# A change to a kernel

A Trainium2 kernel in raw Bass. Each change is traced through the code before it is run; then its result is given, and at the end why.

## The inputs

From the reference program:

~~~python
D_MODEL = 1024
BATCH = 1
SEQ = 256
DEPTH = 2
HEAD_DIM = 64
ROPE_THETA = 500000.0
ROPE_DIM = HEAD_DIM // 4
NORM_EPS = 1e-6
Q_BLOCK = 128
NEG = -1e30
D_FF = 4 * D_MODEL
A_HEADS = 4
A_NOPE = HEAD_DIM - ROPE_DIM
A_VDIM = HEAD_DIM
A_KV_RANK = 128
IDX_HEADS = 4
IDX_DIM = 32
IDX_ROPE = IDX_DIM // 4
DSA_TOPK = 256
B_WIDTH = 256
S5_GROUP = 16
S5_GROUPS = B_WIDTH // S5_GROUP
S5_STATE = 64
S5_DT_MIN = 1e-3
S5_DT_MAX = 1e-1
C_HEADS = 8
C_KV_HEADS = 2
C_GROUP = C_HEADS // C_KV_HEADS
CMP_BLOCK = 32
CMP_STRIDE = 16
SEL_BLOCK = 64
SEL_TOPN = 16
SEL_FORCE = 1e9
WINDOW = 512
D_MIX = A_HEADS * A_VDIM + B_WIDTH + C_HEADS * HEAD_DIM
IN_SIZES = (
    A_HEADS * HEAD_DIM,
    A_KV_RANK,
    ROPE_DIM,
    IDX_HEADS * IDX_DIM,
    IDX_DIM,
    IDX_HEADS,
    B_WIDTH,
    C_HEADS * HEAD_DIM,
    6 * C_KV_HEADS * HEAD_DIM,
    3 * C_HEADS,
)
N_IN = sum(IN_SIZES)
kernel_name = "hybrid_dsa_s5_nsa_parallel_heads"
~~~

The reference program's inputs, by name, type and shape:

~~~text
x: float32 [1, 256, 1024]
positions: int32 [1, 256]
ln1_g: float32 [2, 1024]
w_in: float32 [2, 1024, 2124]
kv_norm_g: float32 [2, 128]
w_uk: float32 [2, 128, 4, 48]
w_uv: float32 [2, 128, 4, 64]
s5_lambda_re: float32 [2, 16, 64]
s5_lambda_im: float32 [2, 16, 64]
s5_log_step: float32 [2, 16]
s5_b_re: float32 [2, 16, 64, 16]
s5_b_im: float32 [2, 16, 64, 16]
s5_c_re: float32 [2, 16, 16, 64]
s5_c_im: float32 [2, 16, 16, 64]
s5_d: float32 [2, 16, 16]
s5_glu_w: float32 [2, 256, 256]
s5_glu_b: float32 [2, 256]
cmp_pos_k: float32 [2, 32, 64]
cmp_pos_v: float32 [2, 32, 64]
cmp_k_w1: float32 [2, 2048, 64]
cmp_k_w2: float32 [2, 64, 64]
cmp_v_w1: float32 [2, 2048, 64]
cmp_v_w2: float32 [2, 64, 64]
gain_a: float32 [2, 256]
gain_b: float32 [2, 256]
gain_c: float32 [2, 512]
w_out: float32 [2, 1024, 1024]
ln2_g: float32 [2, 1024]
w_up: float32 [2, 1024, 4096]
w_down: float32 [2, 4096, 1024]
final_g: float32 [1024]
~~~

## The kernel

This version passes the check below. Parts that the changes do not touch are left out, as marked.

~~~python
from contextlib import ExitStack
import numpy as np
import concourse.bass as bass
from concourse import mybir
F32 = mybir.dt.float32
F32R = mybir.dt.float32r
I32 = mybir.dt.int32
ALU = mybir.AluOpType
ACT = mybir.ActivationFunctionType
AX = mybir.AxisListType
PART = 128
D_MODEL = 1024
SEQ = 256
DEPTH = 2
TT = SEQ // PART
KB = D_MODEL // PART
D_FF = 4 * D_MODEL
EPS = 1e-6
NEG = -1e30
HD = 64
# ... lines 21 to 50 left out
RING = 4
PIECE = 1024
TILES = [(O_CQ - 512, 512), (0, O_CQ - 512), (O_CQ, 512), (O_KC, 512), (O_KC + 512, N_IN - O_KC - 512)]
P_IN = 4 * len(TILES)
P_OUT = 8
CHUNK = 512
CHUNKS = D_FF // CHUNK
PIECES = P_IN + P_OUT + 8 * CHUNKS
P_UP0 = P_IN + P_OUT
assert PIECES % RING == 0 and DEPTH == 2
TWO_LOADS = (P_IN + 1, P_IN + 2, P_IN + 4, P_IN + 5)
def up_at(c):
    return P_UP0 + (8 * c - 4 if c else 0)
def down_at(c):
    return P_UP0 + min(8 * c + 8, 8 * CHUNKS - 4)
def landed(n):
    return 16 * sum(2 if i in TWO_LOADS else 1 for i in range(n % RING, n + 1, RING))
def width(n):
    return 2 * TILES[n // 4][1] if n < P_IN else PIECE
N_B, N_PARAMS = 2, 8
# ... lines 71 to 77 left out
    def __init__(self, sem, per, seed=0):
        self.sem, self.per, self.seed, self.made = sem, per, seed, 0
    def by(self, ins, n=1):
        ins.then_inc(self.sem, n)
        self.made += n
        return ins
    def at(self, layer, k):
        return layer * self.per + (self.seed + k)
class Steps:
    def __init__(self, eng, sem):
        self.eng, self.sem, self.n = eng, sem, 0
    def __call__(self, ins, wait=True):
# ... lines 90 to 95 left out
def trunk(nc, x_in, positions, ln1_g, w_in, kv_norm_g, w_uk, w_uv, s5_lambda_re, s5_lambda_im,
# ... lines 97 to 100 left out
    with ctx:
        def sb(name, shape, dt=F32):
            return ctx.enter_context(nc.sbuf_tensor(name, shape, dt))
        def sig(name, per, seed=0):
            return Signal(ctx.enter_context(nc.semaphore(name)), per, seed)
        with ExitStack() as split:
            h_hi, h_lo, z_hi, z_lo = (split.enter_context(nc.sbuf_tensor(name, shape, F32R)) for name, shape in (
                ("h_hi", [PART, KB, SEQ]), ("h_lo", [PART, KB, SEQ]),
# ... lines 109 to 125 left out
        raw = sb("raw", [PART, RING, PIECE])
        w_hi = sb("w_hi", [PART, RING, PIECE], F32R)
        w_lo = sb("w_lo", [PART, RING, PIECE], F32R)
# ... lines 129 to 132 left out
        o_sq = projf[:, 0:KB * SEQ].rearrange("p (k t) -> p k t", k=KB)
        ident = sb("ident", [PART, PART])
# ... lines 135 to 154 left out
        vcol = sb("vcol", [PART, DEPTH, 85])
        g1, g2, gm = (vcol[:, :, a:a + KB] for a in (0, 24, 40))
# ... lines 157 to 159 left out
        vrow_a = proj[0:40, 1, 0:DEPTH * PART].rearrange("p (l n) -> p l n", l=DEPTH)
        vrow_b = proj[0:45, 1, DEPTH * PART:2 * DEPTH * PART].rearrange("p (l n) -> p l n", l=DEPTH)
        step_rows = proj[32:40, 1, 2 * DEPTH * PART:2 * DEPTH * PART + 2 * DEPTH].rearrange("p (l g) -> p l g", l=DEPTH)
# ... lines 163 to 176 left out
        ct = sb("ct", [PART, DEPTH, 2, PAIRS, 16])
# ... lines 178 to 189 left out
        rg = sb("rg", [PART, 6])
# ... lines 191 to 230 left out
        rk_hbm = [nc.dram_tensor(f"rk_hbm{i}", (16, S5_G, PART), F32).ap() for i in range(DEPTH)]
        pb = [ctx.enter_context(nc.psum_tensor(f"pb{i}", [PART, 512], F32)) for i in range(8)]
        x_loaded = [sig(f"x_loaded{b}", 0) for b in range(4)]
# ... lines 234 to 237 left out
        first, params = sig("first", 0), sig("params", 0)
        rows_a, rows_b, step_row, step_put = sig("rows_a", 0), sig("rows_b", 0), sig("step_row", 0), sig("step_put", 0)
        vec_ps, vec_sb = sig("vec_ps", 0), sig("vec_sb", 0)
        raw_in = [sig(f"raw_in{i}", landed(PIECES - RING + i)) for i in range(RING)]
        hi_made = sig("hi_made", PIECES)
        lo_made = sig("lo_made", PIECES, RING)
        used = sig("used", PIECES, RING)
        x_new = sig("x_new", 16, 3)
        xT_ps = sig("xT_ps", 8)
        h_hi_made = sig("h_hi_made", 24)
        h_lo_made = sig("h_lo_made", 24)
# ... lines 249 to 253 left out
        craw_in = [sig(f"craw_in{i}", 0) for i in range(DEPTH)]
# ... lines 255 to 265 left out
        uc_in = [sig(f"uc_in{i}", 0) for i in range(DEPTH)]
# ... lines 267 to 276 left out
        rk_out = [sig(f"rk_out{i}", 0) for i in range(DEPTH)]
        tk_in = [sig(f"tk_in{i}", 0) for i in range(DEPTH)]
# ... lines 279 to 334 left out
        osq = sig("osq", 4)
        o_added = sig("o_added", 2)
        st_ps = sig("st_ps", 2)
        c_open = sig("c_open", 4)
        relu_sb = sig("relu_sb", CHUNKS)
# ... lines 340 to 346 stand in the diff
        fin_x = sig("fin_x", 0)
        stored = sig("stored", 0)
        v_steps = ctx.enter_context(nc.semaphore("v_steps"))
        a_steps = ctx.enter_context(nc.semaphore("a_steps"))
        p_steps = ctx.enter_context(nc.semaphore("p_steps"))
# ... lines 352 to 354 left out
        def load_b(eng, lyr, s):
            for i, bsrc in enumerate((s5_b_re, s5_b_im)):
                eng.dma_start(braw[:, i], bsrc[lyr].rearrange("(j g) p h -> (g p) j h", g=2)).then_inc(s.sem, 16)
        def load_c(eng, lyr):
            for i, csrc in enumerate((s5_c_re, s5_c_im)):
                for d in range(2):
                    eng.dma_start(craw[:, i, :, d, :], csrc[lyr].rearrange("(a g) h p -> (g h) a p", a=2))\
                        .then_inc(craw_in[lyr].sem, 16)
        def input_rows(eng, lyr, tiles=range(TT)):
            for t in tiles:
                for q in range(4):
                    eng.dma_start(uc[32 * q + 16 * t:32 * q + 16 * t + 16],
                                  proj[:, t, O_U + 64 * q:O_U + 64 * q + 64]).then_inc(uc_in[lyr].sem, 16)
        def lag_rows(eng, lyr):
            for j in range(2):
                eng.dma_start(rk_hbm[lyr][:, 8 * j:8 * j + 8, :].rearrange("i g n -> g i n"),
                              rk[:, j, :]).then_inc(rk_out[lyr].sem, 16)
            eng.wait_ge(rk_out[lyr].sem, 32)
            for s in range(CQ):
                eng.dma_start(tk[16 * s:16 * s + 16, :, s:CQ, :].rearrange("p g s o -> p g (s o)"),
                              rk_hbm[lyr][:, :, 0:PART - 16 * s]).then_inc(tk_in[lyr].sem, 16)
        def load_params(eng, lyr, s, parts=("rows", "k", "v")):
            loads = []
            def ld(dst, src):
                loads.append(eng.dma_start(dst, src).then_inc(s.sem, 16))
            if "rows" in parts:
                ld(ukv[:, 0:192], w_uk[lyr].rearrange("r h n -> r (h n)"))
                ld(ukv[:, 192:448], w_uv[lyr].rearrange("r h n -> r (h n)"))
                ld(glw[:], s5_glu_w[lyr].rearrange("(k p) n -> p k n", p=PART))
            for i, (a, b) in enumerate(((cmp_k_w1, cmp_k_w2), (cmp_v_w1, cmp_v_w2))):
                if "kv"[i] in parts:
                    ld(w1[:, i], a[lyr].rearrange("(q p) e -> p q e", p=PART))
                    for d in range(2 - i):
                        ld((w2d if i == 0 else w2)[HD * i:HD * i + HD, HD * d:HD * d + HD], b[lyr])
# ... lines 389 to 399 stand in the diff
            return src[:, (k % 2) * SEQ:(k % 2 + 1) * SEQ]
        ctx.enter_context(nc.allow_non_contiguous_dma(reason="vectors of parameters, one element a partition"))
        RK_BANK = (7, 0)
        block = ctx.enter_context(nc.Block())
        @block.sync
        def _(sp):
# ... lines 406 to 411 left out
            def first_pieces(lyr, before):
                c0, w = TILES[0]
                for q in range(RING):
                    before(q)
                    raw_in[q].by(sp.dma_start(raw[:, q, 0:2 * w].rearrange("p (k n) -> p k n", k=2),
                                              w_in[lyr].rearrange("(k p) n -> p k n", p=PART)
# ... lines 418 to 430 left out
            for L in range(DEPTH):
                def piece(n, dst, src):
                    sp.wait_ge(lo_made.sem, lo_made.at(L, n + 1 - RING))
                    raw_in[n % RING].by(sp.dma_start(dst, src), 16)
                w_l = w_in[L].rearrange("(k p) n -> p k n", p=PART)
                n = RING
                for c0, w in TILES[1:]:
                    for q in range(4):
                        piece(n, raw[:, n % RING, 0:2 * w].rearrange("p (k n) -> p k n", k=2),
# ... lines 440 to 443 left out
                for half, _, qs, _ in OUT:
                    for q in qs:
                        dst = raw[:, n % RING, :].rearrange("p (k n) -> p k n", k=2)
                        if q < 2:
                            piece(n, dst, wo_l[:, 2 * q:2 * q + 2, half * 512:half * 512 + 512])
                        else:
                            for g in range(C_KV):
                                piece(n, dst[HD * g:HD * g + HD], wo_c[:, g, 2 * q - 4:2 * q - 2, half * 512:half * 512 + 512])
# ... lines 452 to 459 left out
                                    sp.dma_start(ytok[:, t, 64 * g:64 * g + 64],
                                                 yc[32 * g + 16 * t:32 * g + 16 * t + 16].rearrange("p (s n) -> p s n", s=CQ))\
                                        .then_inc(yt_in.sem, 16)
                up_l = w_up[L].rearrange("(k p) n -> p k n", p=PART)
# ... lines 464 to 471 stand in the diff
                up(0)
                for c in range(1, CHUNKS):
                    up(c)
                    down(c - 1)
                    if L == DEPTH - 1 and c == 1:
                        sp.dma_start(fg, final_g.rearrange("(o d) -> o d", o=1).to_broadcast([PART, D_MODEL])).then_inc(fg_in.sem, 16)
                down(CHUNKS - 1)
                if L < DEPTH - 1:
                    first_pieces(L + 1, lambda q: sp.wait_ge(lo_made.sem, lo_made.at(L, PIECES + q + 1 - RING)))
# ... lines 481 to 485 left out
        def _(pool):
            step = Steps(pool, p_steps)
            step(pool.memset(ident[:], 0.0))
            def select(t, pattern, op, fill, base, mul):
                step(pool.affine_select(out=t, in_=t, compare_op=op, fill=fill, base=base,
                                        pattern=pattern, channel_multiplier=mul))
            ident_made.by(pool.affine_select(out=ident[:], in_=ident[:], compare_op=ALU.not_equal, fill=1.0, base=0,
# ... lines 493 to 637 left out
            for L in range(DEPTH):
# ... lines 639 to 650 left out
                def lo_out(n):
                    pool.wait_ge(lo_made.sem, lo_made.at(L, n))
                    pool.wait_ge(hi_made.sem, hi_made.at(L, n + 1))
                    lo_made.by(pool.tensor_tensor(w_lo[:, n % RING, :], raw[:, n % RING, :],
                                                  w_hi[:, n % RING, :].bitcast(F32), ALU.subtract))
                for p in range(UNITS):
# ... lines 657 to 659 left out
                    for m in range(2):
                        i = 2 * (p % 2) + m
                        for t, (a, b) in enumerate(((0, PART), (PART, 384))):
# ... lines 663 to 669 left out
                    if p == 5:
                        pool.wait_ge(a_flag.sem, a_flag.at(L, 1))
                        select(abias[:, 0:PART], [[-1, PART]], ALU.is_ge, NEG, 0, 1)
                        abias_sb.by(pool.affine_select(out=abias[:, 256:384], in_=abias[:, 256:384], compare_op=ALU.is_ge,
                                                       fill=NEG, base=0, pattern=[[-1, PART]], channel_multiplier=1))
# ... lines 675 to 679 left out
                step(add_squares(slice(4, 6), slice(6, 8)))
# ... lines 681 to 683 left out
                rstd(L, 3, rg[:, 2:6], stat[:, 6:10], 1.0)
                rstd(L, 4, rg[:, 0:2], stat[:, 4:6], 1.0)
                rstd(L, 5, r2[:], stat[:, 10:12], D_MODEL)
                if L < DEPTH - 1:
                    pool.wait_ge(h_lo_made.sem, h_lo_made.at(L, 24))
                    pool.wait_ge(h_hi_made.sem, h_hi_made.at(L, 24))
                    load_b(pool, L + 1, first)
                    load_params(pool, L + 1, params)
# ... lines 692 to 698 left out
                if L < DEPTH - 1:
# ... lines 700 to 707 left out
        def _(act):
# ... lines 709 to 717 left out
            def h_parts(L, stage, gains, ks=range(KB)):
                for k in ks:
                    act.wait_ge(xT_ps.sem, xT_ps.at(L, (4 if stage == 2 else 0) + k // 2 + 1))
                    h_hi_made.by(act.activation(h_hi[:, k, :], xT_rows(k, stage),
                                                ACT.Copy, scale=gains[:, k:k + 1]))
            def hi(L, n):
                act.wait_ge(raw_in[n % RING].sem, raw_in[n % RING].at(L, landed(n)))
                act.wait_ge(used.sem, used.at(L, n + 1 - RING))
                hi_made.by(act.activation(w_hi[:, n % RING, 0:width(n)], raw[:, n % RING, 0:width(n)], ACT.Copy))
# ... lines 727 to 732 left out
            for b in range(4):
                cols = slice(b * SEQ, (b + 1) * SEQ)
                act.dma_start(x[:, :, cols], x_in.rearrange("o (t p) d -> p (o t) d", p=PART)[:, :, cols])\
                    .then_inc(x_loaded[b].sem, 16)
# ... lines 737 to 739 left out
            def vectors(i, src, a, b):
                act.wait_ge(vec_ps.sem, i)
                vec_sb.by(act.activation(vcol[:, :, a:b], src[:, 0:DEPTH * (b - a)].rearrange("p (l n) -> p l n", l=DEPTH),
# ... lines 743 to 745 left out
            for L in range(DEPTH):
                if L == 0:
                    step_s5.by(act.activation(sp[:, 0, :], lam[2][:, 0], ACT.Exp))
                for n in range(4):
                    if L == 0:
                        h_parts(L, 0, g1[:, L], (2 * n, 2 * n + 1))
                    hi(L, n)
# ... lines 753 to 760 stand in the diff
                        for i in range(2):
                            m = act.activation(
                                ct[64 * g:64 * g + 64, lyr, i].rearrange("p (a j) h -> p a j h", a=2),
                                pb[bank][64 * g:64 * g + 64, i * SEQ:(i + 1) * SEQ]
                                .rearrange("p (a j g h) -> p g a j h", a=2, j=4, g=2)[:, g], ACT.Copy, scale=1.0 - 2 * i)
# ... lines 766 to 783 left out
                def tile_out(i):
                    c0, w = TILES[i]
                    act.wait_ge(used.sem, used.at(L, 4 * i + 4))
                    for t in range(TT):
                        src = pb[4 + 2 * (i % 2) + t][:, 0:w]
                        dst = proj[:, t, c0:c0 + w]
                        if c0 == O_CQ:
                            src = src.rearrange("p (g j d) -> p g j d", g=2, d=HD)
                            dst = dst.rearrange("p (j g d) -> p g j d", g=2, d=HD)
                        m = act.activation(dst, src, ACT.Copy, scale=r1[:, t:t + 1])
# ... lines 794 to 831 left out
                def s5_tables():
                    act.wait_ge(sw_ps.sem, sw_ps.at(L, 1))
                    for i, b in enumerate((1, 2, 3, 0)):
# ... lines 835 to 909 left out
                def split(first, count):
                    for k in K_ORDER[first:first + count]:
# ... lines 912 to 916 left out
                    for k in K_ORDER[first:first + count]:
                        h_hi_made.by(act.activation(h_hi[:, k, :], out_rows(k), ACT.Copy, scale=gm[:, L, k:k + 1]))
                D = int(L == 0)
                for p in range(UNITS + 2):
                    if p < UNITS:
# ... lines 922 to 924 left out
                        for m in range(2):
                            i = 2 * (p % 2) + m
                            for t, (a, b) in enumerate(((0, PART), (PART, 384))):
# ... lines 928 to 954 left out
                    if p == 4 and L < DEPTH - 1:
# ... lines 956 to 991 left out
                split(6, 2)
                for n in range(24, P_UP0 + 4):
                    if n in (25, 27):
                        i = (n - 25) // 2
# ... lines 996 to 1003 stand in the diff
                    act.wait_ge(used.sem, used.at(L, up_at(c) + 4))
                    for i in range(2):
                        m = act.activation(z_relu[:, i * 512:(i + 1) * 512], pb[2 * par + i][:], ACT.Relu)
                        if i == 0:
# ... lines 1008 to 1018 left out
                for c in range(2, CHUNKS):
                    if L < DEPTH - 1 and c == 2:
                        s5_exp(L + 1)
                    if L < DEPTH - 1 and c == 3:
# ... lines 1023 to 1027 left out
                for n in range(down_at(CHUNKS - 1), PIECES):
                    hi(L, n)
            for t in range(TT):
                for half in range(2):
                    act.wait_ge(x_new.sem, x_new.at(DEPTH - 1, 12 + 2 * t + half + 1))
# ... lines 1033 to 1038 left out
        def _(dve):
# ... lines 1040 to 1045 left out
            def stt(o, a, s, b, op0, op1):
                return dve.scalar_tensor_tensor(out=o, in0=a, scalar=s, in1=b, op0=op0, op1=op1)
            dve.memset(nmx[:], 0.0).then_inc(lo_made.sem, RING)
# ... lines 1049 to 1055 left out
            step_put.by(dve.tensor_copy(vrow_a[32:40].rearrange("p l (g n) -> p l g n", g=2),
                                        step_rows.unsqueeze(3).to_broadcast([8, DEPTH, 2, HD])))
# ... lines 1058 to 1074 left out
            def turn():
                step.all()
                dve.wait_ge(ident_made.sem, 1)
                step(dve.tensor_reduce(m16[:], ident[:].rearrange("p (g o) -> p o g", g=8), AX.X, ALU.add))
# ... lines 1079 to 1095 left out
                A, B = [t[:, 0:TT * heads * m].rearrange("p (t h m) -> p t h m", t=TT, h=heads) for t in scratch]
                tt(A, src, c4, ALU.mult, False)
                tt(B[:, :, :, 0:n], src[:, :, :, n:m], s4[:, :, :, 0:n], ALU.mult, False)
                tt(B[:, :, :, n:m], src[:, :, :, 0:n], s4[:, :, :, n:m], ALU.mult)
                return A, B
# ... lines 1101 to 1120 stand in the diff
                    den(0)
                for n in range(4, 6):
                    lo(n)
                if L == 0:
                    turn()
                    for b in range(4):
                        dve.wait_ge(x_loaded[b].sem, 16)
                    dve.memset(cf[:], 0.0).then_inc(x_new.sem, 3)
                for n in range(6, 8):
                    lo(n)
# ... lines 1131 to 1193 left out
                def s5_lags():
# ... lines 1195 to 1197 left out
                    for j in range(2):
                        m = stt(rk[:, j, 0:16], m16[:], s5d[:, L, j:j + 1], src[:, j, 0:16], ALU.mult, ALU.add)
# ... lines 1200 to 1235 left out
                def index_sum():
                    for h in range(I_HEADS):
                        dve.wait_ge(rel_sb.sem, rel_sb.at(L, h + 1))
                        for t, (a, b) in enumerate(((0, PART), (PART, 384))):
                            if h == 0:
                                ts(isc[:, a:b], rel[:, 0, a:b], cs[:, 3, 4 * t:4 * t + 1], None, ALU.mult, wait=t == 1)
                            else:
                                step(stt(isc[:, a:b], rel[:, h, a:b], cs[:, 3, 4 * t + h:4 * t + h + 1], isc[:, a:b],
# ... lines 1244 to 1258 left out
                def y_cube():
                    dve.wait_ge(y_sq.sem, y_sq.at(L, 1))
                    y_in.by(stt(y2, yt, 1.0, pb[7][:], ALU.add, ALU.mult))
                def y_gelu():
                    dve.wait_ge(y_th.sem, y_th.at(L, 1))
                    y_g.by(stt(yc, y2, 1.0, pb[7][:], ALU.add, ALU.mult))
                def y_glu():
                    dve.wait_ge(yk_half.sem, yk_half.at(L, 1))
                    dve.wait_ge(glu_th.sem, glu_th.at(L, 1))
                    b_made.by(stt(yg, pb[7][:], 1.0, yt, ALU.add, ALU.mult))
                def c_open1():
# ... lines 1270 to 1275 left out
                    step(stt(gt[:, 2, :], gt[:, 1, :], 0.044715, gt[:, 1, :], ALU.mult, ALU.mult))
                    tanh_in.by(stt(gt[:, 1, :], gt[:, 2, :], 1.0, gt[:, 1, :], ALU.add, ALU.mult))
                def c_gelu():
                    step.all()
                    dve.wait_ge(tanh_c.sem, tanh_c.at(L, 1))
                    step(stt(gt[:, 1, :], gt[:, 2, :], 1.0, gt[:, 0, :], ALU.add, ALU.mult))
# ... lines 1282 to 1291 left out
                def c_max():
                    dve.wait_ge(cs_ps.sem, cs_ps.at(L, 1))
                    ps = pb[4][:, 0:SEQ].rearrange("p (h n) -> p h n", n=16)
                    for t in range(TT):
                        step(stt(ps[:, 8 * t:8 * t + 8], ps[:, 8 * t:8 * t + 8], HD ** -0.5,
# ... lines 1297 to 1328 left out
                else:
                    far_re()
                    lo(8)
                index_heads()
                for n in range(9 if L == 0 else 8, 20):
                    lo(n)
# ... lines 1335 to 1347 left out
                assert 8 * sum(works.count(top) for works in (*behind.values(), *between.values())) == TOPK
                for p in range(UNITS + 2):
                    if p < UNITS:
# ... lines 1351 to 1357 left out
                        for m in range(2):
                            i = 2 * (p % 2) + m
                            for t, (a, b) in enumerate(((0, PART), (PART, 384))):
# ... lines 1361 to 1366 left out
                    if 1 <= p <= UNITS:
                        v = p - 1
                        kind, br, b = pairs[v]
                        both = slice(2 * (v % 2), 2 * (v % 2) + 2)
# ... lines 1371 to 1378 left out
                        cf_sb.by(w)
                    for work in between.get(p, ()):
                        work()
                h_rest(8, gm[:, L], out_rows, K_ORDER)
                dve.wait_ge(lo_made.sem, lo_made.at(L, 24))
# ... lines 1384 to 1390 stand in the diff
                    if half in last:
                        dve.wait_ge(x_new.sem, x_new.at(L, 2 * last[half] + 2))
                    for t in range(TT):
                        dst = x[:, t, half * 512:(half + 1) * 512]
# ... lines 1395 to 1403 stand in the diff
                        dve.wait_ge(zlo_sb.sem, zlo_sb.at(L, c))
                    dve.wait_ge(relu_sb.sem, relu_sb.at(L, c + 1))
                    zsq_sb.by(dve.tensor_tensor(z_sq, z_relu, z_relu, ALU.mult))
                    dve.wait_ge(zhi_sb.sem, zhi_sb.at(L, c + 1))
                    zlo_sb.by(dve.tensor_tensor(z_lo[:, par].rearrange("p f t -> p (f t)"), z_sq,
                                                z_hi[:, par].rearrange("p f t -> p (f t)").bitcast(F32), ALU.subtract))
                for n in range(up_at(1), up_at(1) + 4):
                    lo(n)
                square(0)
                for n in range(down_at(0), down_at(0) + 4):
                    lo(n)
                square(1)
                for c in range(2, CHUNKS):
                    if L < DEPTH - 1 and c == 3:
                        den(L + 1)
                    for n in range(up_at(c), up_at(c) + 8):
                        lo(n)
                    square(c)
                for n in range(down_at(CHUNKS - 1), PIECES):
                    lo(n)
                dve.wait_ge(r_made.sem, r_made.at(L, 5))
                tt(r2[:], r2[:], r2[:], ALU.mult)
                if L < DEPTH - 1:
# ... lines 1427 to 1437 stand in the diff
                    dve.wait_ge(fg_in.sem, 16)
                for half in range(2):
                    dst = x[:, t, half * 512:(half + 1) * 512]
                    stt(dst, dst, r1[:, t:t + 1], fg[:, half * 512:(half + 1) * 512], ALU.mult, ALU.mult)\
                        .then_inc(fin_x.sem, 1)
            for t in range(TT):
                for half in range(2):
                    dve.wait_ge(tail_ps.sem, 2 * t + half + 1)
                    dst = x[:, t, half * 512:(half + 1) * 512]
                    x_new.by(stt(dst, pb[4 + 2 * t + half][:], r2[:, t:t + 1], dst, ALU.mult, ALU.add))
                    if (t, half) == (1, 0):
                        dve.wait_ge(x_new.sem, x_new.at(DEPTH - 1, 14))
                        scaled(0)
            dve.wait_ge(x_new.sem, x_new.at(DEPTH, 0))
            scaled(1)
        @block.tensor
        def _(pe):
            pe.nop().then_inc(used.sem, RING)
# ... lines 1456 to 1458 left out
            def mm3(o, lh, ll, rh, rl, start, stop):
                mm(o, lh, rh, start, False)
                mm(o, ll, rh, False, False)
                return mm(o, lh, rl, False, stop)
            def first_vectors():
                pe.wait_ge(rows_a.sem, 16 * 4)
                pe.wait_ge(step_put.sem, 1)
                for lyr in range(DEPTH):
                    m = pe.transpose(pb[6][:, lyr * 40:lyr * 40 + 40], vrow_a[:, lyr, :], ident[0:40, 0:40])
                vec_ps.by(m)
# ... lines 1469 to 1492 stand in the diff
                        if i == 0:
                            pe.wait_ge(h_lo_made.sem, h_lo_made.at(L, 2 * q + 2))
                        for kk in range(2):
                            k = 2 * q + kk
                            for t in range(TT):
                                o = pb[4 + 2 * (i % 2) + t][:, 0:w]
                                tok = slice(t * PART, (t + 1) * PART)
                                m = mm3(o, h_hi[:, k, tok], h_lo[:, k, tok], w_hi[:, n % RING, kk * w:(kk + 1) * w],
                                        w_lo[:, n % RING, kk * w:(kk + 1) * w],
                                        k == 0, k == KB - 1)
                        used.by(m)
                        for work in after.get(q, ()):
                            work()
                def c_transposed(lyr):
                    pe.wait_ge(craw_in[lyr].sem, 64)
                    for i in range(2):
                        for a in range(2):
# ... lines 1510 to 1516 stand in the diff
                        m = pe.transpose(pb[3][:, lyr * 45:lyr * 45 + 45], vrow_b[:, lyr, :], ident[0:45, 0:45])
                    vec_ps.by(m)
                def u_transposed():
                    pe.wait_ge(rel_sb.sem, rel_sb.at(L, 1))
                    pe.wait_ge(uc_sb.sem, uc_sb.at(L, 1))
                    for g in range(4):
                        m = pe.transpose(pb[0][:, g * PART:(g + 1) * PART], up_[:, g, :], ident[:])
                    u_ps.by(m)
                def s5_inputs():
                    pe.wait_ge(prep_w.sem, prep_w.at(L, 1))
                    pe.wait_ge(rel_sb.sem, rel_sb.at(L, I_HEADS))
                    for j in range(PAIRS):
                        if j == 6:
                            pe.wait_ge(u_sb.sem, u_sb.at(L, 1))
                        for i in range(2):
                            b = (1, 2, 3, 0)[j // 2]
                            m = pe.transpose(pb[b][:, (2 * (j % 2) + i) * PART:(2 * (j % 2) + i + 1) * PART],
                                             bp[:, j, i].rearrange("p s h -> p (s h)"), ident[:])
# ... lines 1535 to 1557 left out
                def turned(bank, a, srcs):
                    for src in srcs:
                        for t in range(TT):
                            m = pe.transpose(bank[:, a:a + PART], src[:, t], ident[:])
# ... lines 1562 to 1569 left out
                def index_scores():
# ... lines 1571 to 1575 left out
                    for t, (a, n) in enumerate(((0, PART), (PART, SEQ))):
                        for h in range(I_HEADS):
                            d = slice(I_DIM * h, I_DIM * h + I_DIM)
# ... lines 1579 to 1610 left out
                def next_c():
                    pe.wait_ge(cq_sb.sem, cq_sb.at(L, 2))
                    c_transposed(L + 1)
# ... lines 1614 to 1657 left out
                def s5_near():
                    pe.wait_ge(tk_in[L].sem, 16 * CQ)
                    if L < DEPTH - 1:
# ... lines 1661 to 1667 left out
                def s5_far():
                    pe.wait_ge(ez_made.sem, ez_made.at(L, 1))
                    pe.wait_ge(y_open.sem, y_open.at(L, 1))
                    for g in range(2):
                        if g:
                            pe.wait_ge(y_open.sem, y_open.at(L, 2))
                        h = slice(64 * g, 64 * g + 64)
# ... lines 1675 to 1680 left out
                def y_turned():
                    pe.wait_ge(yt_in.sem, yt_in.at(L, 16 * 8))
                    pe.wait_ge(y_g.sem, y_g.at(L, 1))
                    for k in range(2):
                        for t in range(TT):
                            m = pe.transpose(pb[7][:, k * SEQ + t * PART:k * SEQ + (t + 1) * PART],
                                             ytok[:, t, k * PART:(k + 1) * PART], ident[:])
# ... lines 1688 to 1709 left out
                def c_transpose():
                    pe.wait_ge(pc_made.sem, pc_made.at(L, 1))
                    for t in range(TT):
                        m = pe.transpose(pb[4][:, t * PART:(t + 1) * PART], pc[:, t].rearrange("p h n -> p (h n)"),
                                         ident[:])
                    pcT_ps.by(m)
                def c_values():
                    pe.wait_ge(pcT_sb.sem, pcT_sb.at(L, 1))
                    for b in (0, 2, 1, 3):
                        if b == 1:
                            pe.wait_ge(c_open.sem, c_open.at(L, 2))
                        d = slice(32 * b, 32 * b + 32)
                        c_open.by(mm(pb[5 + b // 2][:, (b % 2) * SEQ:(b % 2 + 1) * SEQ],
                                     vbd[d].rearrange("p g d -> p (g d)"), pcT[d], False, b < 3))
                def out_piece(n, half, q, banks, start, stop):
                    ready(n)
                    for kk in range(2):
                        k = 2 * q + kk
                        for t in range(TT):
                            tok = slice(t * PART, (t + 1) * PART)
                            m = mm3(pb[banks[t]][:], h_hi[:, k, tok], h_lo[:, k, tok],
                                    w_hi[:, n % RING, kk * 512:(kk + 1) * 512],
                                    w_lo[:, n % RING, kk * 512:(kk + 1) * 512],
                                    start and kk == 0, stop and kk == 1)
                    used.by(m)
                def out_first():
                    half, _, qs, banks = OUT[0]
                    pe.wait_ge(h_lo_made.sem, h_lo_made.at(L, 10))
                    out_piece(P_IN, half, qs[0], banks, True, True)
# ... lines 1739 to 1745 left out
                for p in range(UNITS + 4):
                    if p < UNITS:
# ... lines 1748 to 1759 left out
                        for t, (a, n) in enumerate(((0, PART), (PART, SEQ))):
                            for m in range(2):
                                d = slice(HD * m, HD * m + HD)
                                w = mm(pb[m][:, a:a + n], q[d, t * PART:(t + 1) * PART], k[d, 0:n], t == 0, True)
                        s_ps.by(w)
                    if 3 <= p < UNITS + 3:
# ... lines 1766 to 1772 left out
                        for m in range(2):
                            for c in range(3):
                                w = pe.transpose(pb[2 + m][:, c * PART:(c + 1) * PART],
                                                 pn[:, 2 * (v % 2) + m, c * PART:(c + 1) * PART], ident[:])
                        pT_ps.by(w)
                    if p >= 4:
# ... lines 1779 to 1783 left out
                        if v == 2:
                            pe.wait_ge(cq_sb.sem, cq_sb.at(L, 2))
                            if L < DEPTH - 1:
# ... lines 1787 to 1802 left out
                        work()
                def sums_of(groups):
                    for g in groups:
                        for t in range(TT):
                            m = mm(pb[7][:, 4 + 2 * g + t:5 + 2 * g + t], o_sq[:, 2 * g, t * PART:(t + 1) * PART],
# ... lines 1808 to 1817 stand in the diff
                        if n == P_IN + 2:
                            pe.wait_ge(o_added.sem, o_added.at(L, 1))
                            sums_of((1, 2))
                        if n == P_IN + 4:
# ... lines 1822 to 1828 stand in the diff
                    for q in range(4):
                        ready(up_at(c) + q)
# ... lines 1831 to 1843 stand in the diff
                               w_hi[:, f, half * 512:(half + 1) * 512], w_lo[:, f, half * 512:(half + 1) * 512],
                               c == 0 and f == 0, stop)
                def down(c):
                    pe.wait_ge(zlo_sb.sem, zlo_sb.at(L, c + 1))
                    for f in range(4):
                        ready(down_at(c) + f)
                        for t in range(TT):
                            for half in range(2):
                                m = down_mm(c, f, t, half, False)
                        used.by(m)
                up(0)
                for c in range(1, CHUNKS):
                    up(c)
                    down(c - 1)
                pe.wait_ge(zlo_sb.sem, zlo_sb.at(L, CHUNKS))
                if L == DEPTH - 1:
                    for t in range(TT):
                        for half in range(2):
                            for f in range(4):
                                if (t, half) == (0, 0):
                                    ready(PIECES - 4 + f)
# ... lines 1865 to 1882 stand in the diff
        "gain_c", "w_out", "ln2_g", "w_up", "w_down", "final_g"]
def kernel(**inputs):
    import concourse.bacc as bacc
    from concourse.bass_utils import run_bass_kernel_spmd
    nc = bacc.Bacc("TRN2", target_bir_lowering=False, num_devices=1)
# ... lines 1888 to 1896 left out
~~~

## The check

Each version is built for the chip and then run in the instruction-level simulator with its race detector on. The run must end, and the outputs must be finite and agree with the reference within bounds. A version can fail by a data race, a semaphore race, a deadlock, NaN or inf, wrong values, a read of memory that it has not written, or a refusal by the build. The simulator fills memory that was never written with NaN and refuses most reads of bytes that still belong to an earlier tile.

## Change 1, to the kernel above

~~~diff
--- before.py
+++ after.py
@@ -340,7 +340,8 @@
         zsq_sb = sig("zsq_sb", CHUNKS)
         zhi_sb = sig("zhi_sb", CHUNKS)
         zlo_sb = sig("zlo_sb", CHUNKS)
-        down_ps = sig("down_ps", 1)
+        out_t0 = sig("out_t0", 1)
+        down_ps, down_t0 = sig("down_ps", 1), sig("down_t0", 1)
         tail_ps = sig("tail_ps", 0)
         tail_sq = sig("tail_sq", 0)
         tail_r = sig("tail_r", 0)
@@ -389,11 +390,12 @@
         OUT = [(0, 1, (1,), (0, 1)), (0, 2, (2, 3), (2, 3)), (1, 1, (1,), (5, 6)),
                (1, 2, (2, 3), (0, 1)), (0, 0, (0,), (2, 3)), (1, 0, (0,), (5, 6))]
         OUT_DONE = [P_IN + sum(len(qs) for _, _, qs, _ in OUT[:s + 1]) for s in range(len(OUT))]
+        UP_ORDER = (2, 3, 0, 1, 4, 5, 6, 7)
         K_ORDER = (2, 3, 4, 5, 6, 7, 0, 1)
         def s5_loaded(occ):
             return (first.sem if occ else first0.sem), 16 * N_B
         def xT_rows(k, stage):
-            bank = (0, 1, 2, 3)[k // 2] if stage == 0 else (4, 7, 5, 6)[k // 2]
+            bank = (0, 1, 2, 3)[k // 2] if stage == 0 else (4, 7, 2, 3)[k // 2]
             return pb[bank][:, (k % 2) * SEQ:(k % 2 + 1) * SEQ]
         def out_rows(k):
             src = {0: pb[4], 1: yg, 2: pb[5], 3: pb[6]}[k // 2]
@@ -464,8 +466,9 @@
                 down_l = w_down[L].rearrange("(f p) n -> p f n", p=PART)
                 def up(c):
                     for q in range(4):
+                        k = UP_ORDER[2 * q] if c == 0 else 2 * q
                         piece(up_at(c) + q, raw[:, q, :].rearrange("p (k n) -> p k n", k=2),
-                              up_l[:, 2 * q:2 * q + 2, c * CHUNK:(c + 1) * CHUNK])
+                              up_l[:, k:k + 2, c * CHUNK:(c + 1) * CHUNK])
                 def down(c):
                     for q in range(4):
                         piece(down_at(c) + q, raw[:, q, :], down_l[:, c * 4 + q, :])
@@ -753,8 +756,10 @@
                     if L == 0 and n == 0:
                         act.wait_ge(lrs_s5.sem, lrs_s5.at(0, 1))
                         mag_s5.by(act.activation(sp[:, 1, :], sp[:, 21, :], ACT.Exp))
-                    if L:
+                    if L and n < 2:
                         h_parts(L, 0, g1[:, L], (2 * n, 2 * n + 1))
+                if L:
+                    h_parts(L, 0, g1[:, L], range(4, KB))
                 def c_table(lyr, bank):
                     act.wait_ge(ct_ps.sem, ct_ps.at(lyr, 1))
                     for g in range(2):
@@ -996,8 +1001,12 @@
                         act.wait_ge(st_ps.sem, st_ps.at(L, i + 1))
                         a, b = ((6, 10), (4, 6))[i]
                         sq_sum.by(act.activation(stat[:, a:b], pb[7][:, a:b], ACT.Copy))
+                    if n == P_UP0 + 3:
+                        h_parts(L, 2, g2[:, L], (2, 3))
+                        act.wait_ge(used.sem, used.at(L, P_UP0))
+                        h_parts(L, 2, g2[:, L], (0, 1))
                     hi(L, n)
-                h_parts(L, 2, g2[:, L])
+                h_parts(L, 2, g2[:, L], range(4, KB))
                 sums(L, 10, sq_sum.by)
                 def relu(c):
                     par = c % 2
@@ -1101,20 +1110,21 @@
             def heads_of(t, off, n, w):
                 return t[:, :, off:off + n * w].rearrange("p t (h w) -> p t h w", w=w)
             for L in range(DEPTH):
-                def lo(n):
-                    dve.wait_ge(hi_made.sem, hi_made.at(L, n + 1))
+                def lo(n, ahead=0):
+                    dve.wait_ge(hi_made.sem, hi_made.at(L + ahead, n + 1))
                     lo_made.by(dve.tensor_tensor(w_lo[:, n % RING, 0:width(n)], raw[:, n % RING, 0:width(n)],
                                                  w_hi[:, n % RING, 0:width(n)].bitcast(F32), ALU.subtract))
-                def h_rest(base, gains, src_of, order=range(KB), first=0, count=KB):
+                def h_rest(base, gains, src_of, order=range(KB), first=0, count=KB, ahead=0):
                     for i in range(first, first + count):
                         k = order[i]
-                        dve.wait_ge(h_hi_made.sem, h_hi_made.at(L, base + (i | 1) + 1))
+                        dve.wait_ge(h_hi_made.sem, h_hi_made.at(L + ahead, base + (i | 1) + 1))
                         h_lo_made.by(stt(h_lo[:, k, :], src_of(k), gains[:, k:k + 1],
                                          h_hi[:, k, :].bitcast(F32), ALU.mult, ALU.subtract))
                 for n in range(4):
-                    if L:
+                    if L and n:
                         lo(n)
-                    h_rest(0, g1[:, L], lambda k: xT_rows(k, 0), first=2 * n, count=2)
+                    if L == 0 or n:
+                        h_rest(0, g1[:, L], lambda k: xT_rows(k, 0), first=2 * n, count=2)
                     if L == 0:
                         lo(n)
                 if L == 0:
@@ -1384,7 +1394,7 @@
                 lo(24)
                 dve.wait_ge(r_made.sem, r_made.at(L, 3))
                 last = {}
-                for s, (half, g, _, banks) in enumerate(OUT):
+                for s, (half, g, _, banks) in enumerate(OUT[:-1]):
                     dve.wait_ge(used.sem, used.at(L, OUT_DONE[s]))
                     if g == 0:
                         dve.wait_ge(r_made.sem, r_made.at(L, 4))
@@ -1395,9 +1405,20 @@
                         x_new.by(stt(dst, pb[banks[t]][:], rg[:, 2 * g + t:2 * g + t + 1], dst,
                                      ALU.mult, ALU.add))
                     last[half] = s
-                    for n in ((25,), (26,), (27,), (28, 29), (30,), (31,))[s]:
+                    for n in ((25,), (26,), (27,), (28, 29), ())[s]:
                         lo(n)
-                h_rest(16, g2[:, L], lambda k: xT_rows(k, 2))
+                dve.wait_ge(x_new.sem, x_new.at(L, 8))
+                for t in range(TT):
+                    if t == 0:
+                        dve.wait_ge(out_t0.sem, out_t0.at(L, 1))
+                    else:
+                        dve.wait_ge(used.sem, used.at(L, P_UP0))
+                    dst = x[:, t, 512:1024]
+                    x_new.by(stt(dst, pb[5 + t][:], rg[:, t:t + 1], dst, ALU.mult, ALU.add))
+                    h_rest(16, g2[:, L], lambda k: xT_rows(k, 2), UP_ORDER, 2 * t, 2)
+                lo(30)
+                h_rest(16, g2[:, L], lambda k: xT_rows(k, 2), UP_ORDER, 4, 4)
+                lo(31)
                 def square(c):
                     par = c % 2
                     if c:
@@ -1427,11 +1448,17 @@
                     for half in range(2):
                         if half == 0:
                             dve.wait_ge(down_ps.sem, down_ps.at(L, 1))
-                        else:
-                            dve.wait_ge(used.sem, used.at(L, PIECES))
                         for t in range(TT):
+                            if (half, t) == (1, 0):
+                                dve.wait_ge(down_t0.sem, down_t0.at(L, 1))
+                            if (half, t) == (1, 1):
+                                dve.wait_ge(used.sem, used.at(L, PIECES))
                             dst = x[:, t, half * 512:(half + 1) * 512]
                             x_new.by(stt(dst, pb[4 + 2 * t + half][:], r2[:, t:t + 1], dst, ALU.mult, ALU.add))
+                            if (half, t) == (0, 1):
+                                lo(0, 1)
+                            if (half, t) == (1, 0):
+                                h_rest(0, g1[:, L + 1], lambda k: xT_rows(k, 0), first=0, count=2, ahead=1)
             def scaled(t):
                 dve.wait_ge(tail_r.sem, t + 1)
                 if t == 0:
@@ -1469,24 +1496,38 @@
             for L in range(DEPTH):
                 def ready(n):
                     pe.wait_ge(lo_made.sem, lo_made.at(L, n + 1))
-                def transpose_x(k_new, stage):
+                def x_turned(k, t, stage):
+                    return pe.transpose(xT_rows(k, stage)[:, t * PART:(t + 1) * PART],
+                                        x[:, t, k * PART:(k + 1) * PART], ident[:])
+                def transpose_first(lyr, k_new, stage):
+                    pe.wait_ge(x_new.sem, x_new.at(lyr, k_new - 2))
+                    for k in range(4):
+                        for t in range(TT):
+                            m = x_turned(k, t, stage)
+                        if k % 2:
+                            xT_ps.by(m)
+                def transpose_second(k_new, stage):
+                    for t in range(TT):
+                        pe.wait_ge(x_new.sem, x_new.at(L, k_new - 1 + t))
+                        for k in range(4, KB):
+                            m = x_turned(k, t, stage)
+                            if k % 2 and t:
+                                xT_ps.by(m)
+                if L == 0:
                     for b in range(4):
-                        if L == 0 and stage == 0:
-                            pe.wait_ge(x_loaded[b].sem, 16)
-                        elif b % 2 == 0:
-                            pe.wait_ge(x_new.sem, x_new.at(L, k_new - 2 + b))
+                        pe.wait_ge(x_loaded[b].sem, 16)
                         for k in (2 * b, 2 * b + 1):
                             for t in range(TT):
-                                m = pe.transpose(xT_rows(k, stage)[:, t * PART:(t + 1) * PART],
-                                                 x[:, t, k * PART:(k + 1) * PART], ident[:])
+                                m = x_turned(k, t, 0)
                         xT_ps.by(m)
-                        if L == 0 and stage == 0 and b == 0:
+                        if b == 0:
                             first_vectors()
-                transpose_x(0, 0)
                 def tile(i, after={}):
                     c0, w = TILES[i]
                     if i >= 2:
                         pe.wait_ge(tile_sb.sem, tile_sb.at(L, i - 1))
+                    if L and i == 0:
+                        pe.wait_ge(x_new.sem, x_new.at(L, -1))
                     for q in range(4):
                         n = 4 * i + q
                         ready(n)
@@ -1510,7 +1551,7 @@
                             m = pe.transpose(pb[(1, 6)[lyr]][:, (2 * i + a) * PART:(2 * i + a + 1) * PART],
                                              craw[:, i, a].rearrange("p d s -> p (d s)"), ident[:])
                     ct_ps.by(m)
-                tile(0, {2: (lambda: c_transposed(0),)} if L == 0 else {})
+                tile(0, {2: (lambda: c_transposed(0),)} if L == 0 else {0: (lambda: transpose_second(0, 0),)})
                 if L == 0:
                     pe.wait_ge(rows_b.sem, 16 * 9)
                     for lyr in range(DEPTH):
@@ -1808,10 +1849,10 @@
                                    inv[:, g // 2:g // 2 + 1], (g, t) in ((1, 0), (0, 0)), True)
                     st_ps.by(m)
                 n = P_IN + 1
-                for s, (half, g, qs, banks) in enumerate(OUT[1:], 1):
+                for s, (half, g, qs, banks) in enumerate(OUT[1:-1], 1):
                     if s >= 3:
                         pe.wait_ge(x_new.sem, x_new.at(L, 2 * (s - 2)))
-                    pe.wait_ge(h_lo_made.sem, h_lo_made.at(L, (10, 14, 14, 14, 16, 16)[s]))
+                    pe.wait_ge(h_lo_made.sem, h_lo_made.at(L, (10, 14, 14, 14, 16)[s]))
                     for q in qs:
                         out_piece(n, half, q, banks, q == qs[0], q == qs[-1])
                         n += 1
@@ -1822,7 +1863,18 @@
                             pe.wait_ge(o_added.sem, o_added.at(L, 2))
                             pe.wait_ge(sq_sum.sem, sq_sum.at(L, 3))
                             sums_of((0,))
-                transpose_x(12, 2)
+                pe.wait_ge(x_new.sem, x_new.at(L, 6))
+                ready(P_UP0 - 1)
+                for t in range(TT):
+                    for k in range(2):
+                        tok = slice(t * PART, (t + 1) * PART)
+                        m = mm3(pb[5 + t][:], h_hi[:, k, tok], h_lo[:, k, tok],
+                                w_hi[:, (P_UP0 - 1) % RING, k * 512:(k + 1) * 512],
+                                w_lo[:, (P_UP0 - 1) % RING, k * 512:(k + 1) * 512], k == 0, k == 1)
+                    if t == 0:
+                        out_t0.by(m)
+                        transpose_first(L, 12, 2)
+                used.by(m)
                 def up(c):
                     if c >= 2:
                         pe.wait_ge(relu_sb.sem, relu_sb.at(L, c - 1))
@@ -1831,13 +1883,15 @@
                         if c == 0:
                             pe.wait_ge(h_lo_made.sem, h_lo_made.at(L, 16 + 2 * q + 2))
                         for kk in range(2):
-                            k = 2 * q + kk
+                            k = UP_ORDER[2 * q + kk] if c == 0 else 2 * q + kk
                             for f in range(4):
                                 col = slice(kk * 512 + f * PART, kk * 512 + (f + 1) * PART)
                                 m = mm3(pb[2 * (c % 2) + f // 2][:, (f % 2) * SEQ:(f % 2 + 1) * SEQ],
                                         w_hi[:, q, col], w_lo[:, q, col], h_hi[:, k, :], h_lo[:, k, :],
-                                        k == 0 and f % 2 == 0, k == KB - 1)
+                                        (q, kk) == (0, 0) and f % 2 == 0, (q, kk) == (3, 1))
                         used.by(m)
+                        if (c, q) == (0, 0):
+                            transpose_second(12, 2)
                 def down_mm(c, f, t, half, stop):
                     tok = slice(t * PART, (t + 1) * PART)
                     return mm3(pb[4 + 2 * t + half][:], z_hi[:, c % 2, f, tok], z_lo[:, c % 2, f, tok],
@@ -1865,18 +1919,21 @@
                                 m = down_mm(CHUNKS - 1, f, t, half, f == 3)
                             tail_ps.by(m)
                     break
-                for half in range(2):
-                    for f in range(4):
-                        if half == 0:
-                            ready(PIECES - 4 + f)
-                        for t in range(TT):
-                            m = down_mm(CHUNKS - 1, f, t, half, f == 3)
-                        if half == 1:
-                            used.by(m)
-                    if half == 0:
-                        down_ps.by(m)
-                if L < DEPTH - 1:
-                    pe.wait_ge(params.sem, 16 * N_PARAMS)
+                for f in range(4):
+                    ready(PIECES - 4 + f)
+                    for t in range(TT):
+                        m = down_mm(CHUNKS - 1, f, t, 0, f == 3)
+                down_ps.by(m)
+                for t in range(TT):
+                    m = down_mm(CHUNKS - 1, 0, t, 1, False)
+                used.by(m)
+                for f in range(1, 4):
+                    m = down_mm(CHUNKS - 1, f, 0, 1, f == 3)
+                down_t0.by(m)
+                transpose_first(L + 1, 0, 0)
+                for f in range(1, 4):
+                    used.by(down_mm(CHUNKS - 1, f, 1, 1, f == 3))
+                pe.wait_ge(params.sem, 16 * N_PARAMS)
 _INS = ["x", "positions", "ln1_g", "w_in", "kv_norm_g", "w_uk", "w_uv", "s5_lambda_re", "s5_lambda_im",
         "s5_log_step", "s5_b_re", "s5_b_im", "s5_c_re", "s5_c_im", "s5_d", "s5_glu_w", "s5_glu_b",
         "cmp_pos_k", "cmp_pos_v", "cmp_k_w1", "cmp_k_w2", "cmp_v_w1", "cmp_v_w2", "gain_a", "gain_b",
~~~

### Trace

1. The hunks, in order.
 - Signals: adds `out_t0` and `down_t0`.
 - Tables: adds `UP_ORDER`; stage-2 `xT_rows` banks go from (4,7,5,6) to (4,7,2,3).
 - SP: `up(0)` loads k pairs 2,0,4,6.
 - ACT: layer-1 `h_parts` is split, k 0..3 in the `hi` loop and 4..7 after it; stage 2 does k 2,3 then 0,1 before `hi(31)`, the rest after.
 - DVE: `lo` and `h_rest` gain `ahead`; the last OUT entry is taken per token tile; layer-1 `lo(0)` and the first `h_rest` move into the end of layer 0.
 - PE: `transpose_x` is split into `transpose_first` and `transpose_second`; the last out piece, `up(0)` and the last `down` are reordered.

2. Constants: TILES has five entries, so P_IN=20, P_UP0=28, PIECES=20+8+64=92. `x_new` has per 16 and seed 3. A layer makes 5·2 increments in `OUT[:-1]`, 2 for the last entry and 4 for down, which is 16. `used` and `lo_made` have seed 4.

3. Do the stage-2 `x_new` waits match? `transpose_first(L, 12, 2)` waits for at(L,10). Entries 0..4 have halves 0,0,1,1,0, so at 10 half 0 is complete, and k 0..3 lie in columns 0..511. `transpose_second` waits for at(L,11) and at(L,12), the t=0 and t=1 sums of half 1. DVE's `x_new.at(L, 8)` covers entry 3, the previous writer of half 1. They match.

4. Are the stage-2 banks free?
 - pb4 was the attention result, read by `h_rest` with base 8; PE waits for `h_lo_made` 16 at s=4.
 - pb7 held the statistics. ACT copies them before `hi(25)` and `hi(27)`, and `ready(P_UP0 - 1)` needs `lo(27)`, which needs that `hi(27)`.
 - pb2 and pb3 held entry 4, whose DVE reads are within `x_new` 10.
 - pb5 and pb6 held entry 2; `x_new.at(L, 6)` covers it, the wait the old s=5 trip made.

 All four are ordered.

5. Does `up(1)` overwrite pb2/pb3 while they are still read? `up(1)` uses banks 2 and 3. `up(0)` at q=3 waits for `h_lo_made` 24, so DVE has read all eight blocks, and DVE itself waited for ACT. `up(0)` writes pb0/pb1, last read for `x_new` 8. `down(0)` into pb4..7 follows, with pb5/pb6 covered by the waits for 11 and 12. Closed.

6. Could `h_hi` be overwritten under a matmul? The last piece uses k 0 and 1. ACT first writes k 2,3 after `xT_ps` 6, later than every matmul on k 2,3; the Trainium skill's TensorE page states that matmuls complete in program order. It then waits `used.at(L, P_UP0)`, the t=1 matmul, before k 0,1. DVE's `h_rest` with UP_ORDER takes k 2,3 after `h_hi_made` 18, and k 0,1 after `used` 28 and `h_hi_made` 20. The two writers and the reader stay apart.

7. Do ACT and DVE meet in one bank? The PSUM page makes even two reads of one bank by two engines a collision. `h_rest` waits for base+(i|1)+1, so both blocks of a bank are finished on ACT: pb7 at 18, pb4 at 20, pb2 at 22, pb3 at 24. In `transpose_second`, `xT_ps` is raised only at t=1 for k=5 and k=7; ACT reads pb2 while PE finishes pb3. DVE reads pb5 after `out_t0` while PE writes pb6. No shared bank at once.

8. Can the stage-2 chain lock? DVE at s=4 needs `used` 27, raised by `out_piece(26)`. PE transposes after `x_new` 10. ACT passes `hi(28)`, `hi(29)`, `hi(30)` on `used` 25, 26, 27, then needs `xT_ps` 6. DVE at t=0 needs `out_t0` and `h_hi_made` 18; PE's t=1 matmul waits for neither. `used` 28 frees ACT's k 0,1 and DVE's t=1. `up(0)` q=0 needs `lo(28)` and `h_lo_made` 18; q=1 needs `lo(29)` and 20, both before `lo(30)`. q=2 needs `lo(30)` and 22; ACT gets there through `hi(31)`, on `used` 28 and a raw load needing `lo_made` 28. q=3 needs `lo(31)`, which waits only for `hi_made` 32. The chain runs out.

9. Do weights and accumulation follow UP_ORDER? q=0 loads rows 2,3 and multiplies h k=2,3; q=1 pairs 0,1. The start is (q,kk)=(0,0) with f even: f=0 clears the bank and f=1 overwrites in its other half, whose bits are clear. The inserted transposes go to other banks. Stop is at (3,1), and the sum covers every k once.

10. The end of layer 0. Half 0 finishes with `down_ps`. Half 1 does f=0 for both t, and `used` becomes at(0,89); t=0 f=1..3 gives `down_t0`; then the transposes; then t=1 f=1..3 gives 90, 91, 92. Is slot 0 free at 89? Its readers, both halves of f=0, are issued earlier. Slots 1..3 are freed after their t=1 reads. Layer-1 `hi(0)` waits used.at(1,-3), which is 89. Correct.

11. Does `transpose_first(L + 1, 0, 0)` lock with DVE? It waits at(1,-2), or at(0,14), made by DVE after `down_ps`. `lo(0, 1)` then needs `hi(1,0)`: raw data released by `lo(88)`, and `used` 89. DVE next needs `down_t0`, then `h_hi_made.at(1,2)`, for which ACT needs `xT_ps.at(1,1)`, from the transposes after 14. The final DVE wait, `used` 92, has no dependence on DVE beyond 14. No cycle. Banks 0..3 are free because PE waited `zlo_sb` CHUNKS, past the last relu. h k 0,1 had their last reader in `up(7)`.

12. Layer 1 start: `tile(0)` waits at(1,-1), so pb4 and pb5 have been read; `transpose_second` after q=0 waits for 15 and 16, so pb7 is read before tile 1. DVE skips n=0, then runs `lo(1)`, k 2,3, `lo(2)`, k 4,5. ACT runs `hi(1)`, k 2,3, `hi(2)`, `hi(3)`, k 4..7; `xT_ps` 3 and 4 come after q=0, whose own waits in the loop are `lo(0)` and `h_lo_made` 2. Counts total 8 per stage. No trip is done twice or skipped.

13. The removed guard around `params` is harmless, since the last layer reaches `break`. `sums(L, 10, ...)` still follows `xT_ps` 8. Two semaphores are added; the total cannot be formed from the printed lines. The bodies of `sums` and the aliases of some buffers are left out.

14. Every new wait has its increment, and each moved bank has a closing wait. The riskiest access is the early h k 0,1 write during the last out piece, closed by `act.wait_ge(used.sem, used.at(L, P_UP0))`. The forecast is a pass, with the unseen bodies as the remaining doubt.

Verdict before the run: it passes the check (chance of passing: 87 in 100).

### Result

The version passed the check. It also gave the right result on a Trainium2 chip.

## Why change 1 passed

A near version failed with a data race:

~~~text
RaceCondition: Single-core race (core 0)
WRITE(h_hi) without proper synchronization with prior op READ(h_hi) which is PE instruction #735, but this WRITE is only synchronized with PE instructions through #728.
Prior Instruction I-4634 :  PE Matmult out=[dt.float32@pb6_set:[[512, 128], [1, 512]]] in=[dt.float32r@w_lo_set+3072:[[4096, 128], [1, 512]], dt.float32r@h_hi_set+128:[[2048, 128], [1, 128]]] start_tensor_calc=False stop_tensor_calc=False tile_size=(128, 128) tile_position=(0, 0) 
[cut]
~~~

From that version to this one:

~~~diff
--- before.py
+++ after.py
@@ -391,4 +391,5 @@
                (1, 2, (2, 3), (0, 1)), (0, 0, (0,), (2, 3)), (1, 0, (0,), (5, 6))]
         OUT_DONE = [P_IN + sum(len(qs) for _, _, qs, _ in OUT[:s + 1]) for s in range(len(OUT))]
+        UP_ORDER = (2, 3, 0, 1, 4, 5, 6, 7)
         K_ORDER = (2, 3, 4, 5, 6, 7, 0, 1)
         def s5_loaded(occ):
@@ -466,6 +467,7 @@
                 def up(c):
                     for q in range(4):
+                        k = UP_ORDER[2 * q] if c == 0 else 2 * q
                         piece(up_at(c) + q, raw[:, q, :].rearrange("p (k n) -> p k n", k=2),
-                              up_l[:, 2 * q:2 * q + 2, c * CHUNK:(c + 1) * CHUNK])
+                              up_l[:, k:k + 2, c * CHUNK:(c + 1) * CHUNK])
                 def down(c):
                     for q in range(4):
@@ -1001,5 +1003,7 @@
                         sq_sum.by(act.activation(stat[:, a:b], pb[7][:, a:b], ACT.Copy))
                     if n == P_UP0 + 3:
-                        h_parts(L, 2, g2[:, L], range(4))
+                        h_parts(L, 2, g2[:, L], (2, 3))
+                        act.wait_ge(used.sem, used.at(L, P_UP0))
+                        h_parts(L, 2, g2[:, L], (0, 1))
                     hi(L, n)
                 h_parts(L, 2, g2[:, L], range(4, KB))
@@ -1412,7 +1416,7 @@
                     dst = x[:, t, 512:1024]
                     x_new.by(stt(dst, pb[5 + t][:], rg[:, t:t + 1], dst, ALU.mult, ALU.add))
-                    h_rest(16, g2[:, L], lambda k: xT_rows(k, 2), first=2 * t, count=2)
+                    h_rest(16, g2[:, L], lambda k: xT_rows(k, 2), UP_ORDER, 2 * t, 2)
                 lo(30)
-                h_rest(16, g2[:, L], lambda k: xT_rows(k, 2), first=4, count=4)
+                h_rest(16, g2[:, L], lambda k: xT_rows(k, 2), UP_ORDER, 4, 4)
                 lo(31)
                 def square(c):
@@ -1880,10 +1884,10 @@
                             pe.wait_ge(h_lo_made.sem, h_lo_made.at(L, 16 + 2 * q + 2))
                         for kk in range(2):
-                            k = 2 * q + kk
+                            k = UP_ORDER[2 * q + kk] if c == 0 else 2 * q + kk
                             for f in range(4):
                                 col = slice(kk * 512 + f * PART, kk * 512 + (f + 1) * PART)
                                 m = mm3(pb[2 * (c % 2) + f // 2][:, (f % 2) * SEQ:(f % 2 + 1) * SEQ],
                                         w_hi[:, q, col], w_lo[:, q, col], h_hi[:, k, :], h_lo[:, k, :],
-                                        k == 0 and f % 2 == 0, k == KB - 1)
+                                        (q, kk) == (0, 0) and f % 2 == 0, (q, kk) == (3, 1))
                         used.by(m)
                         if (c, q) == (0, 0):
~~~

The place most likely to break is ACT's early write of `h_hi` for stage 2, issued while PE still runs the last out piece. That piece multiplies k 0 and 1, first for t=0, then, after `transpose_first(L, 12, 2)`, for t=1. `xT_ps` 6 is raised by those transposes, so it orders ACT behind the t=0 matmuls only.

The version that passed writes k 2,3 first, whose readers in the out pieces were issued before the transposes, and then holds k 0,1 behind `act.wait_ge(used.sem, used.at(L, P_UP0))`. `used` reaches that value on the last t=1 matmul. `UP_ORDER` carries the same order through the loads, `h_rest` and `up(0)`.

The near version ran `h_parts(L, 2, g2[:, L], range(4))` with no such wait. Its message names a matmul into `pb6_set` reading `h_hi_set+128` over 128 columns: k=0, tokens 128 to 255, the t=1 half. The write was synchronized through PE #728, while the read is #735. The rule, from the message and the code: a write to bytes of a buffer that another engine reads needs a wait that covers the last reader of those bytes, here, for k 0,1, one on a semaphore raised by the last t=1 matmul.

The trace in hindsight. The forecast was right. Step 6 decided it: it names the t=1 matmul, the wait on `used` 28 and the reason k 2,3 may go earlier. The pass settles step 13's doubt about the semaphore count, and the unseen `sums` body as far as these runs exercise it. Step 4 rests in part on left-out lines for what pb4 and pb7 held before, and step 13 says so of `sums` and the buffer aliases.

To carry over. When an operation split by token tile lets the next stage start between the halves, check that each early overwrite of an operand that the second half still reads waits for a semaphore raised by the second half, not by the work placed between them.
